# A change to a kernel

A Trainium2 kernel in raw Bass. Each change is traced through the code before it is run; then its result is given, and at the end why.

## The inputs

From the reference program:

~~~python
D_MODEL = 1024
BATCH = 1
SEQ = 512
DEPTH = 2
N_META = 16
CHUNK = 128
PAD = CHUNK - N_META
EPS = 1e-6
SSD_HEADS = 16
SSD_HEAD_DIM = 64
SSD_D_INNER = SSD_HEADS * SSD_HEAD_DIM
SSD_GROUPS = 2
SSD_HEADS_PER_GROUP = SSD_HEADS // SSD_GROUPS
SSD_STATE = 128
SSD_CONV = 4
SSD_CONV_CH = SSD_D_INNER + 2 * SSD_GROUPS * SSD_STATE
MLA_HEADS = 16
MLA_NOPE = 64
MLA_ROPE = 32
MLA_V = 64
MLA_Q_RANK = 384
MLA_KV_RANK = 256
ROPE_BASE = 10000.0
IN_SPLITS = (SSD_D_INNER, SSD_CONV_CH, SSD_HEADS, MLA_Q_RANK, MLA_KV_RANK, MLA_ROPE)
D_IN = sum(IN_SPLITS)
AB_WIDTH = SSD_D_INNER + MLA_HEADS * MLA_V
LRU_WIDTH = 1280
LRU_BLOCKS = 10
LRU_BLOCK = LRU_WIDTH // LRU_BLOCKS
LRU_CONV = 4
LRU_C = 8.0
D_FF = 4 * D_MODEL
N_EVEN = (DEPTH + 1) // 2
N_ODD = DEPTH // 2
kernel_name = 'hybrid_ssd_mla_rglru_sandwich_meta'
~~~

The reference program's inputs, by name, type and shape:

~~~text
x: float32 [1, 512, 1024]
meta_tokens: float32 [16, 1024]
mix_pre_g: float32 [2, 1024]
mix_post_g: float32 [2, 1024]
mlp_pre_g: float32 [2, 1024]
mlp_post_g: float32 [2, 1024]
w_up: float32 [2, 1024, 4096]
w_down: float32 [2, 4096, 1024]
w_in: float32 [1, 1024, 3248]
ssd_conv_w: float32 [1, 4, 1536]
ssd_conv_b: float32 [1, 1536]
ssd_dt_bias: float32 [1, 16]
ssd_a_log: float32 [1, 16]
ssd_d: float32 [1, 16]
ssd_norm_g: float32 [1, 1024]
mla_q_norm_g: float32 [1, 384]
mla_w_q_up: float32 [1, 384, 1536]
mla_kv_norm_g: float32 [1, 256]
mla_w_kv_up: float32 [1, 256, 2048]
w_out_ab: float32 [1, 2048, 1024]
rg_w_x: float32 [1, 1024, 1280]
rg_w_y: float32 [1, 1024, 1280]
rg_conv_w: float32 [1, 4, 1280]
rg_conv_b: float32 [1, 1280]
rg_w_a: float32 [1, 10, 128, 128]
rg_b_a: float32 [1, 1280]
rg_w_i: float32 [1, 10, 128, 128]
rg_b_i: float32 [1, 1280]
rg_lambda: float32 [1, 1280]
rg_w_out: float32 [1, 1280, 1024]
~~~

## The kernel

This version passes the check below. Parts that the changes do not touch are left out, as marked.

~~~python
from contextlib import ExitStack
import concourse.bass as bass
from concourse import mybir
F32 = mybir.dt.float32
F32R = mybir.dt.float32r
ACT = mybir.ActivationFunctionType
ALU = mybir.AluOpType
AX = mybir.AxisListType
P = 128
D = 1024
KT = D // P
SEQ = 512
META = 16
T = META + SEQ
# ... lines 15 to 17 left out
INNER = 1024
XBC = 1536
DT_COL = INNER + XBC
CQ_COL = DT_COL + 16
CKV_COL = CQ_COL + 384
KR_COL = CKV_COL + 256
HEADS = 16
# ... lines 25 to 30 left out
PACK_A = {"mix_pre_g": (0, 16), "mix_post_g": (16, 16), "mlp_pre_g": (32, 16), "mlp_post_g": (48, 16),
          "ssd_conv_w": (64, 48), "ssd_conv_b": (112, 12)}
PACK_B = {"ssd_norm_g": (0, 8), "mla_q_norm_g": (8, 3), "mla_kv_norm_g": (11, 2), "rg_conv_w": (13, 40),
          "rg_conv_b": (53, 10), "rg_b_a": (63, 10), "rg_b_i": (73, 10), "rg_lambda": (83, 10)}
ROWS_A, ROWS_B = 124, 93
CONSTS = 4 + 1 + len(PACK_A) + len(PACK_B) + 3
# ... lines 37 to 43 stand in the diff
for _n, _k, _, _ in STREAM:
    FIRST[_n] = _b
    _b += _k
BLOCKS = _b
_of = [row for row in STREAM for _ in range(row[1])]
def landed(b):
    return 16 * sum(_of[i][2] for i in range(b % 2, b + 1, 2))
# ... lines 51 to 63 stand in the diff
def build(nc, A, out):
    with ExitStack() as ctx:
        def sem(name):
            return ctx.enter_context(nc.semaphore(name))
        TB = 4 * T
        base = (nc.sbuf_base + 31) // 32 * 32
        def at(name, tile, shape, dt=F32, extra=0):
            return nc.alloc_sbuf_tensor_at(name, shape, dt, offset=base + tile * TB + extra)
        H = at("h_res", 0, [P, KT, T])
        RAW = at("w_raw", 8, [P, 2, 2048])
# ... lines 74 to 76 left out
        RS = at("rstd", Z0, [P, T])
        SQA = at("sq_sum", Z0 + 1, [P, T])
        SQT = at("sq_tmp", Z0 + 2, [P, 2, T])
        TMP = at("tmp", Z0 + 4, [P, 2, T])
        U0 = Z0 + 6
        UHI = at("u_hi", U0, [P, 16, T], F32R)
        ULO = at("u_lo", U0 + 16, [P, 16, T], F32R)
# ... lines 84 to 87 left out
        M = at("mix_out", M0, [P, KT, T])
# ... lines 89 to 93 left out
        CS = at("rope_cs", C0 + 1, [P, T])
        VA = at("vec_a", C0 + 2, [P, ROWS_A])
        VB = at("vec_b", C0 + 2, [P, ROWS_B], F32, 512)
        heads_in = at("heads_in", C0 + 2, [P, 2, HEADS], F32, 1024)
        expA = at("exp_a", C0 + 2, [P, HEADS], F32, 1152)
        dskip = at("d_skip", C0 + 2, [P, KT], F32, 1216)
        dtb = at("dt_bias", C0 + 2, [HEADS, 1], F32, 1248)
        cl = at("lru_c", C0 + 2, [P, LT], F32, 1280)
        eps = at("eps", C0 + 2, [P, 1], F32, 1600)
        LAM = at("lam_work", C0 + 2, [P, 4, LT], F32, 1440)
        assert base + (C0 + 4) * TB <= nc.sbuf_usable_end, (base, C0)
        XN = at("x_rows", U0, [P, 4, D])
        MN = at("meta_rows", U0 + 8, [META, D])
        PKA = at("pack_a", U0 + 10, [ROWS_A, P])
        PKB = at("pack_b", U0 + 10, [ROWS_B, P], F32, 512)
        C5 = at("latent_raw", U0, [P, 5, T])
        MISC = at("misc", U0 + 5, [P, T])
        CACC = at("conv_acc", U0 + 6, [P, 2, T])
# ... lines 112 to 117 stand in the diff
        DTC = at("dt_work", U0, [HEADS, 4, T])
        YT = at("ssd_y", U0 + 1, [P, KT, P])
        XS = at("ssd_chunk", U0 + 3, [P, 12, P])
        DTT = at("ssd_dt", U0 + 6, [P, 5, HEADS])
        DA = at("ssd_da", U0 + 6, [P, 5, HEADS], F32, 320)
        DTE = at("ssd_to_end", U0 + 6, [P, HEADS], F32, 640)
        CD = at("ssd_chunk_decay", U0 + 6, [P, HEADS], F32, 704)
        ACS = at("ssd_acs", U0 + 6, [P, HEADS], F32, 768)
        DAC = at("ssd_da_chunk", U0 + 6, [P, HEADS], F32, 832)
        MT = at("ssd_mt", U0 + 28, [P, HEADS, P])
        E = at("ssd_decay", A0, [P, HEADS, P])
        ER = at("ssd_exp", A0 + 4, [P, HEADS, P])
        HST = at("ssd_state", A0 + 8, [P, HEADS, VD])
        XDT = at("ssd_xdt", A0 + 10, [P, HEADS, VD])
        XDE = at("ssd_xde", A0 + 12, [P, HEADS, VD])
# ... lines 133 to 161 left out
        def sg(name):
            if name not in made:
                made[name] = ctx.enter_context(nc.semaphore(name))
            return made[name]
        def step(name, what):
            return sg(("pre_" if name.startswith("prep") else "norm_") + what)
        def g_tile(q, w, rows=slice(0, P)):
            return PS[rows, 2 * q:2 * q + 2, 0:w // 2]
        def two(ap):
            if len(ap.shape) == 3:
                return ap.rearrange("p o (h t) -> p (o h) t", h=2)
            return ap.rearrange("p (h t) -> p h t", h=2)
        def vec(name, j):
            if name in PACK_A:
                return VA[:, bass.ds(PACK_A[name][0] + j, 1)]
            return VB[:, bass.ds(PACK_B[name][0] + j, 1)]
# ... lines 178 to 203 left out
        def _(sp):
            for c in range(4):
                sp.dma_start(XN[:, c, :], A["x"][0, P * c:P * (c + 1), :]).then_inc(sg("x_landed"), 16)
            def wait_slot(b):
                sp.wait_ge(sg("w_hi_made"), b - 1)
                sp.wait_ge(sg("w_lo_made"), b - 1)
            def put(s, src, k=KT):
                m = src.shape[1]
# ... lines 212 to 238 stand in the diff
                landed_s = sg(f"w_landed_{s}")
                q = RAW[:, s, 0:768].rearrange("p (k h c) -> p k h c", k=3, h=2)
                kv = RAW[:, s, 768:1280].rearrange("p (v k h c) -> p v k h c", v=2, k=2, h=2)
                hs = bass.ds(pair * 2, 2)
                for k in range(3):
                    sp.dma_start(q[:, k, :, 0:96], wq[:, k, hs, :]).then_inc(landed_s, 16)
                    sp.dma_start(q[:, k, :, 96:112], wq[:, k, hs, 80:96]).then_inc(landed_s, 16)
                    sp.dma_start(q[:, k, :, 112:128], wq[:, k, hs, 64:80]).then_inc(landed_s, 16)
                for k in range(2):
                    for v in range(2):
                        sp.dma_start(kv[:, v, k], wkv[:, k, hs, VD * v:VD * (v + 1)]).then_inc(landed_s, 16)
            b0 = FIRST["att"]
            with sp.Fori(0, 4) as i:
                for s in range(2):
                    wait_slot(i * 2 + b0 + s)
                    put_heads((b0 + s) % 2, i * 2 + s)
            b0 = FIRST["wout"]
            with sp.Fori(0, 4) as i:
                for s in range(2):
                    wait_slot(i * 2 + b0 + s)
                    put((b0 + s) % 2, A["w_out_ab"][0, D * s:D * (s + 1), bass.ds(i * 256, 256)])
            def mlp(layer):
                b0 = FIRST[f"mlp{layer}"]
                for f in range(2):
                    with sp.Fori(0, 4) as i:
                        for s in range(2):
                            wait_slot(i * 2 + b0 + 16 * f + s)
                            put((b0 + s) % 2, A["w_up"][layer, :, bass.ds(i * 512 + DFF // 2 * f + 256 * s, 256)])
                    with sp.Fori(0, 4) as i:
                        for s in range(2):
                            wait_slot(i * 2 + b0 + 16 * f + 8 + s)
# ... lines 270 to 276 left out
            b0 = FIRST["lru"]
            names = ("rg_w_x", "rg_w_y")
            for s in range(2):
                wait_slot(b0 + s)
                put((b0 + s) % 2, A[names[s]][0, :, 0:256])
            sp.wait_ge(sg("fuse_term"), 2 * KT)
            for s in range(2):
                put_gates(s, s)
            with sp.Fori(1, LT // 2) as i:
                for s in range(2):
                    wait_slot(i * 2 + b0 + s)
                    put((b0 + s) % 2, A[names[s]][0, :, bass.ds(i * 256, 256)])
                for s in range(2):
                    sp.wait_ge(sg("gw_hi_made"), i * 2 + s - 1)
                    sp.wait_ge(sg("gw_lo_made"), i * 2 + s - 1)
                    put_gates(s, i * 2 + s)
            b0 = FIRST["rgo"]
            with sp.Fori(0, 4) as i:
                for s in range(2):
                    wait_slot(i * 2 + b0 + s)
                    put((b0 + s) % 2, A["rg_w_out"][0, :, bass.ds(i * 256 + P * s, P)], k=LT)
            mlp(1)
            for c in range(4):
                sp.wait_ge(sg("out_rows_act"), c + 1)
                sp.wait_ge(sg("out_rows_dve"), c + 1)
                sp.dma_start(out[0, P * c:P * (c + 1), :], OUTN[:, c, :]).then_inc(sg("out_stored"), 16)
            sp.wait_ge(sg("out_stored"), 64)
        @block.gpsimd
        def _(pool):
            pool.memset(ones[:, :], 1.0).then_inc(sg("ones_ready"), 1)
            pool.memset(eps[:, :], EPS).then_inc(sg("ones_ready"), 1)
            pool.memset(SQA[:, :], 0.0).then_inc(sg("sqa_zero"), 1)
            pool.sem_inc(sg("m_summed"), 2)
            def sums(first, n, c0):
                with pool.Fori(0, n // 2) as i:
                    for s in range(2):
                        pool.wait_ge(sg("m_squared"), i * 2 + first + s + 1)
                        pool.wait_ge(sg("m_summed"), i * 2 + first + s + 2)
                        pool.tensor_tensor(SQA[:, c0:T], SQA[:, c0:T], SQT[:, s, c0:T], ALU.add
                                           ).then_inc(sg("m_summed"), 1)
            def residual(u, c0):
                for k in range(KT):
                    pool.wait_ge(sg("fuse_term"), KT * u + k + 1)
                    pool.tensor_tensor(H[:, k, c0:T], H[:, k, c0:T], TMP[:, k % 2, c0:T], ALU.add
# ... lines 321 to 324 left out
            def squares_up(first, c0):
                with pool.Fori(0, 8) as i:
                    for s in range(2):
                        pool.wait_ge(sg("g_evac"), i * 2 + first + s + 3)
                        pool.tensor_tensor(SQT[:, s, c0:T], TMP[:, s, c0:T], TMP[:, s, c0:T], ALU.mult
                                           ).then_inc(sg("up_square"), 1)
            def ssd(c, it=None):
# ... lines 332 to 338 left out
                if c > 0:
                    pool.wait_ge(sg("ssd_cd"), v)
                    pool.wait_ge(sg("ssd_y_mm"), v)
                    pool.tensor_tensor(HST[:, :, :], HST[:, :, :], CD[:, :].unsqueeze(2).to_broadcast([P, HEADS, VD]),
                                       ALU.mult).then_inc(sg("ssd_state_decayed"), 1)
                pool.wait_ge(sg("ssd_y_out"), v)
                z = Z[:, :, bass.ds(t0, L)]
                pool.tensor_tensor(z, z, YT[:, :, 0:L], ALU.mult).then_inc(sg("ssd_y_done"), 1)
            pool.wait_ge(sg("sqa_zero"), 1)
            pool.memset(XRAW[:, :, 0:3], 0.0).then_inc(sg("halo_ready"), 1)
            pool.wait_ge(sg("d_skip_ready"), 2)
            pool.wait_ge(sg("z_ready"), 8)
# ... lines 351 to 355 left out
            pool.wait_ge(step("yn", "ss"), 5 + KT)
# ... lines 357 to 373 left out
            def lru_input_gated(j):
                for s in range(2):
                    pool.wait_ge(sg("lru_i"), j * 2 + (s + 2))
                    pool.tensor_tensor(IG[:, s, :], IG[:, s, :], LACC[:, s, :], ALU.mult).then_inc(sg("lru_ix"), 1)
# ... lines 378 to 389 left out
        def _(act):
            landed_c = sg("consts_landed")
            for name, dst in (("c_ident", ident), ("c_neg", neg), ("c_triu", triu), ("c_cs", CS)):
                act.dma_start(dst[:, :], A[name]).then_inc(landed_c, 16)
            act.dma_start(MN[:, :], A["meta_tokens"]).then_inc(landed_c, 16)
            for pack, dst in ((PACK_A, PKA), (PACK_B, PKB)):
                for name, (row, n) in pack.items():
                    src = A[name]
                    src = src.rearrange("a b c -> (a b c)") if len(src.shape) == 3 else src.rearrange("a b -> (a b)")
                    act.dma_start(dst[row:row + n, :], src.rearrange("(n p) -> n p", p=P)).then_inc(landed_c, 16)
            act.dma_start(heads_in[:, 0, :], A["ssd_a_log"].to_broadcast([P, HEADS])).then_inc(landed_c, 16)
            act.dma_start(heads_in[:, 1, :], A["ssd_d"].to_broadcast([P, HEADS])).then_inc(landed_c, 16)
            act.dma_start(dtb[:, :], A["ssd_dt_bias"].rearrange("a b -> b a"), allow_slow_non_contiguous=True
                          ).then_inc(landed_c, 16)
            def split(b, i=0, turns=1):
                at_b = placed(b, i, turns)
                if at_b:
                    s, n, landed_at, free_at = at_b
                    act.wait_ge(sg(f"w_landed_{s}"), landed_at)
                    act.wait_ge(sg("w_used"), free_at)
                    act.activation(WHI[:, s, 0:n], RAW[:, s, 0:n], ACT.Copy).then_inc(sg("w_hi_made"), 1)
            for tau in range(5):
                t0, L = CHUNKS[tau]
                act.wait_ge(sg("x_turned"), 2 * tau + 1)
                act.copy(H[:, 0:4, t0:t0 + L], PS[:, 4 + 2 * tau % 4, :].rearrange("p (k t) -> p k t", k=4)[:, :, 0:L]
                         ).then_inc(sg("x_in_act"), 1)
            split(0)
            split(1)
            def prep(u, name, layer, c0, after):
                name_u, t = f"prep{u}", KT * u
                for k in range(KT):
                    if after:
                        act.wait_ge(sg("fuse_h"), t - KT + k + 1)
                    act.activation(AHI[:, k, c0:T], H[:, k, c0:T], ACT.Identity, scale=vec(name, KT * layer + k)
                                   ).then_inc(step(name_u, "hi"), 1)
# ... lines 425 to 428 left out
                act.activation(two(RS[:, c0:T]), g_tile(2, T - c0), ACT.Sqrt, scale=1.0 / D, bias=eps[:, :]).then_inc(step(name_u, "root"), 1)
            act.wait_ge(sg("vecs_ready"), 2)
            act.wait_ge(sg("x_in_act"), 5)
            act.wait_ge(sg("x_in_dve"), 5)
            act.wait_ge(sg("ones_ready"), 2)
# ... lines 434 to 479 stand in the diff
                act.wait_ge(sg(f"{name}_step"), 2)
                act.activation(x[:, 2, :], x[:, 1, :], ACT.Exp).then_inc(sg(f"{name}_act"), 1)
# ... lines 482 to 487 stand in the diff
                t0, L, v = chunk(c, it)
                act.wait_ge(sg("ssd_r_mm"), v)
                if c > 0:
                    act.wait_ge(sg("ssd_y_mm"), v - 1)
# ... lines 492 to 502 left out
                if ahead:
# ... lines 504 to 506 left out
                    stage(META if c == 0 else it * P + (META + P), P)
            act.wait_ge(sg("xbc_ready"), 12)
            act.wait_ge(sg("k_rope"), 1)
            act.wait_ge(sg("dt_turned"), 1)
            stage(0, META)
            ssd(0)
            with act.Fori(0, 3) as it:
# ... lines 514 to 520 stand in the diff
                        act.copy(KB[rows, s, h, :], KRS[64:96, :]).then_inc(sg("k_rope_placed"), 1)
            act.activation(ident_r[:, :], ident[:, :], ACT.Copy).then_inc(sg("mask_r"), 1)
            act.activation(neg_r[:, :], neg[:, :], ACT.Copy).then_inc(sg("mask_r"), 1)
            def keys_out(i, s):
                act.wait_ge(sg("tile_done"), i * 6 + (3 * s + DONE["att"] + 3))
                act.copy(two(KB[0:64, s, 0, :]), g_tile(3, T, slice(0, 64))).then_inc(sg("k_first"), 1)
                act.copy(two(KB[0:64, s, 1, :]), g_tile(3, T, slice(64, 128))).then_inc(sg("k_ready"), 1)
            def values_out(i, s):
                act.wait_ge(sg("w_used"), i * 2 + (s + FIRST["att"] + 3))
# ... lines 530 to 533 left out
            def att_high(i, s):
                act.wait_ge(sg("o_mm"), i * 20 + (10 * s + 10))
                act.activation(UHI[:, bass.ds(i * 2 + (s + KT), 1), META:T], PS[:, 4 + s:5 + s, :], ACT.Copy
# ... lines 537 to 566 left out
            def square(t, m, s, c0, i):
                act.wait_ge(sg("g_evac"), i * 2 + t + s + 3)
# ... lines 569 to 584 left out
            def post_root(u, c0):
                act.wait_ge(sg("fuse_ss"), u + 1)
                act.activation(two(RP[:, c0:T]), g_tile(2, T - c0), ACT.Sqrt, scale=1.0 / D, bias=eps[:, :]).then_inc(sg("fuse_root"), 1)
            def mlp(layer, c0):
                b0, t0 = FIRST[f"mlp{layer}"], G_FIRST[f"mlp{layer}"]
                for f in range(2):
                    with act.Fori(0, 4) as i:
                        for s in range(2):
                            for q in range(2):
                                n = i * 4 + 2 * s + q
                                act.wait_ge(sg("g_evac"), n + t0 + 24 * f + 3)
# ... lines 596 to 618 left out
            def lru_tap3(i, s):
                if not isinstance(i, int) or i > 0:
                    act.wait_ge(sg("lru_ix"), i * 2 + (s - 1))
                act.wait_ge(sg("g_evac"), i * 4 + s + t_lru + 3)
                act.activation(LACC[:, s, :], LRAW[:, s, 3:T + 3], ACT.Identity, scale=vec("rg_conv_w", i * 2 + s + 30),
                               bias=vec("rg_conv_b", i * 2 + s)).then_inc(sg("lconv_tap3"), 1)
# ... lines 625 to 627 left out
            def lru_gates(i):
                for s in range(2):
# ... lines 630 to 633 left out
                    act.activation(two(IG[:, s, :]), g_tile(3, T), ACT.Sigmoid, bias=vec("rg_b_i", n)).then_inc(sg("lru_i"), 1)
# ... lines 635 to 644 left out
            def lru_roots(j):
                for s in range(2):
                    act.wait_ge(sg("lru_q"), j * 2 + (s + 1))
                    act.activation(TH[:, s, :], TH[:, s, :], ACT.Sqrt, scale=-1.0).then_inc(sg("lru_root"), 1)
            def lru_gelu(j):
                for s in range(2):
                    act.wait_ge(sg("g_evac"), j * 4 + (s + 2 + t_lru + 3))
# ... lines 652 to 696 left out
        def _(pe):
            pe.sem_inc(sg("w_used"), 2)
            pe.wait_ge(sg("consts_landed"), 16 * CONSTS)
            for tau in range(5):
# ... lines 701 to 703 left out
                for j in range(2):
                    if tau >= 2:
                        pe.wait_ge(sg("x_in_dve" if j else "x_in_act"), tau - 1)
                    for k in range(4):
                        cols = slice(P * (4 * j + k), P * (4 * j + k + 1))
                        src = XN[:, tau - 1, cols] if tau else MN[:, cols]
# ... lines 710 to 714 left out
            def sum_squares(name, n, c0=0):
                w = (T - c0) // 2
                t, _ = BEFORE[name]
                for k in range(n):
                    pe.wait_ge(step(name, "sq"), t + k + 1)
                    for h in range(2):
                        mm = pe.matmul(PS[:, 4 + h, 0:w], ones[:, :], SQT[:, k % 2, c0 + h * w:c0 + (h + 1) * w],
                                       start=(k == 0), stop=(k == n - 1))
                    mm.then_inc(step(name, "ss"), 1)
            def product(q, ks, weight, x, c0=0, first=True, last=True, banks=None):
                w = (T - c0) // 2
                for k in ks:
                    (whi, wlo), (xhi, xlo) = weight(k), x(k)
                    for p, (a, b) in enumerate(((whi, xhi), (whi, xlo), (wlo, xhi))):
# ... lines 729 to 736 left out
            def weights(s, m, width=256, ks=KT, base=0):
                def get(k):
                    c = base + k % ks * width + m * P
                    return WHI[:, s, c:c + P], WLO[:, s, c:c + P]
                return get
# ... lines 742 to 751 stand in the diff
                w = (T - c0) // 2
                before, _ = BEFORE[name]
                take(b)
                pe.wait_ge(sg("g_evac"), t + 2)
                if before:
                    pe.wait_ge(sg("fuse_root"), BEFORE[name][1])
                for k in range(KT):
# ... lines 759 to 763 left out
                    pe.wait_ge(step(name, "lo"), before + k + 1)
                    for q in range(2):
                        mm = product(q, [k], weights(b % 2, q), normed, c0, first=(k == 0), last=(k == KT - 1))
                        if k == KT - 1:
# ... lines 768 to 781 stand in the diff
                t0, L = CHUNKS[tau]
                mm = pe.transpose(PS[0:L, 7, HEADS * tau:HEADS * (tau + 1)], DTC[:, 0, t0:t0 + L],
                                  ident[0:HEADS, 0:HEADS])
            mm.then_inc(sg("dt_turned"), 1)
            def decay_sums(c, it, v_before):
# ... lines 787 to 790 left out
                for h in range(HEADS):
# ... lines 792 to 841 left out
            pe.wait_ge(step("kvn", "lo"), 5)
# ... lines 843 to 958 left out
            def down(b, t, c0, i, ready=None):
                for s in range(2):
# ... lines 961 to 964 left out
                    for q in range(2):
                        if s == 0:
                            pe.wait_ge(sg("g_evac"), i * 2 + t + q + 1)
# ... lines 968 to 979 left out
            def mlp(layer, c0):
                b0, t0 = FIRST[f"mlp{layer}"], G_FIRST[f"mlp{layer}"]
# ... lines 982 to 993 left out
            down(FIRST["wout"], G_FIRST["wout"], 0, 0, lambda: (pe.wait_ge(sg("att_lo"), 8), pe.wait_ge(sg("meta_lo"), 8)))
# ... lines 995 to 999 left out
            b0, t0 = FIRST["lru"], G_FIRST["lru"]
            def lru_turn(i):
                if isinstance(i, int):
                    first_block("prep2", b0, t0)
                    pe.wait_ge(step("prep2", "root"), 3)
# ... lines 1005 to 1007 left out
                for s in range(2):
                    pe.wait_ge(sg("g_evac"), i * 4 + t0 + 2 + s + 1)
# ... lines 1010 to 1026 left out
            for ks in (range(LT - 2), range(LT - 2, LT)):
                for s in range(2):
                    if ks[0] == 0:
                        take(b + s)
                        pe.wait_ge(sg("g_evac"), t + s + 1)
# ... lines 1032 to 1037 left out
            with pe.Fori(1, 4) as i:
                for s in range(2):
                    take(b + s, i)
                    pe.wait_ge(sg("g_evac"), i * 2 + t + s + 1)
# ... lines 1042 to 1058 left out
        def _(dve):
            dve.sem_inc(sg("g_evac"), 2)
            def split(b, i=0, turns=1):
                at_b = placed(b, i, turns)
                if at_b:
                    s, n, _, free_at = at_b
                    dve.wait_ge(sg("w_hi_made"), free_at)
                    dve.tensor_tensor(WLO[:, s, 0:n], RAW[:, s, 0:n], WHI[:, s, 0:n].bitcast(F32), ALU.subtract
                                      ).then_inc(sg("w_lo_made"), 1)
# ... lines 1068 to 1084 left out
            def rstd(name, dst, c0=0):
                root, n = (step(name, "root"), BEFORE[name][1] + 1) if name in BEFORE else (sg("fuse_root"), int(name[4:]) + 1)
                dve.wait_ge(root, n)
                dve.reciprocal(dst[:, c0:T], dst[:, c0:T]).then_inc(sg("rstd_made"), 1)
                rstd.made += 1
                dve.wait_ge(sg("rstd_made"), rstd.made)
            rstd.made = 0
            def low_part(u, k, name, layer, c0):
                dve.wait_ge(step(f"prep{u}", "hi"), KT * u + k + 1)
                dve.scalar_tensor_tensor(out=ALO[:, k, c0:T], in0=H[:, k, c0:T], scalar=vec(name, KT * layer + k),
                                         in1=AHI[:, k, c0:T].bitcast(F32), op0=ALU.mult, op1=ALU.subtract
                                         ).then_inc(step(f"prep{u}", "lo"), 1)
# ... lines 1097 to 1099 left out
            rstd("prep0", RS)
            def tile_out(dst, q, c0=0, rows=slice(0, P)):
                return dve.tensor_tensor(two(dst), g_tile(q, T - c0, rows), two(RS[rows, c0:T]), ALU.mult)
            def done(stage, q, block_no, i, per_i, tiles_i):
                if q == 0:
                    dve.wait_ge(sg("tile_done"), i * tiles_i + DONE[stage] + block_no + 1)
                else:
                    dve.wait_ge(sg("w_used"), i * per_i + FIRST[stage] + block_no + 3)
            def taps(x, acc, weight, m, names, n, own):
                dve.wait_ge(sg(names[3]), n)
                dve.wait_ge(sg("g_evac"), own)
                for j in range(3):
                    dve.scalar_tensor_tensor(out=acc, in0=x[:, j:T + j], scalar=vec(weight, m(j)), in1=acc,
                                             op0=ALU.mult, op1=ALU.add).then_inc(sg(names[j]), 1)
                    if j < 2:
# ... lines 1115 to 1165 stand in the diff
                first().then_inc(step, 1)
                dve.wait_ge(step, 1)
                dve.scalar_tensor_tensor(out=x1, in0=x0, scalar=-1.0, in1=x0, op0=ALU.mult, op1=ALU.min
                                         ).then_inc(step, 1)
                dve.wait_ge(done_act, 1)
                dve.tensor_scalar(x1, e, 1.0, None, ALU.add).then_inc(step, 1)
                dve.wait_ge(done_act, 2)
                dve.wait_ge(step, 3)
                dve.tensor_scalar(x1, x1, -1.0, 1e-30, ALU.add, ALU.max).then_inc(step, 1)
                dve.wait_ge(step, 4)
                dve.reciprocal(x1, x1).then_inc(step, 1)
                dve.tensor_tensor(ln, ln, e, ALU.mult).then_inc(step, 1)
                dve.wait_ge(step, 6)
                dve.tensor_tensor(ln, ln, x1, ALU.mult).then_inc(step, 1)
                dve.wait_ge(step, 7)
                dve.tensor_scalar(x1, e, -0.5, 1.0, ALU.mult, ALU.add).then_inc(step, 1)
                dve.wait_ge(step, 8)
                dve.tensor_tensor(x1, x1, e, ALU.mult).then_inc(step, 1)
                dve.wait_ge(step, 9)
                dve.tensor_tensor(ln, ln, x1, ALU.max).then_inc(step, 1)
                dve.wait_ge(step, 10)
# ... lines 1187 to 1193 stand in the diff
            dve.tensor_copy(DTT[0:META, 0, :], turned[0:META, 0, :]).then_inc(sg("dt_rows"), 1)
            dve.tensor_copy(DTT[:, 1:5, :], turned[:, 1:5, :]).then_inc(sg("dt_rows"), 1)
            dve.wait_ge(sg("dt_rows"), 2)
            dve.scalar_tensor_tensor(out=DA[0:META, 0, :], in0=DTT[0:META, 0, :], scalar=-1.0, in1=expA[0:META, :],
                                     op0=ALU.mult, op1=ALU.mult).then_inc(sg("da_rows"), 1)
            dve.scalar_tensor_tensor(out=DA[:, 1:5, :], in0=DTT[:, 1:5, :], scalar=-1.0,
                                     in1=expA[:, :].unsqueeze(1).to_broadcast([P, 4, HEADS]),
                                     op0=ALU.mult, op1=ALU.mult).then_inc(sg("da_rows"), 1)
# ... lines 1202 to 1207 left out
            def ssd(c, it=None, ahead=True):
                t0, L, v = chunk(c, it)
                tau = slice(0, 1) if c == 0 else bass.ds(it + 1, 1)
                rows = slice(0, L)
                dve.wait_ge(sg("ssd_cb_mm"), v)
                dve.tensor_copy(ACS[rows, :], PS[rows, 6, 0:HEADS]).then_inc(sg("ssd_acs"), 1)
                dve.tensor_tensor(CBM[rows, :, 0:L],
                                  PS[rows, 6, P:3 * P].rearrange("p (g l) -> p g l", g=2)[:, :, 0:L],
                                  triu[rows, 0:L].unsqueeze(1).to_broadcast([L, 2, L]), ALU.mult).then_inc(sg("ssd_cb"), 1)
# ... lines 1217 to 1237 left out
                dve.tensor_tensor(XDT[rows, :, :].rearrange("p (b h) d -> p b h d", b=2), heads_of(PS[rows, 4:6, :]),
                                  dtt.unsqueeze(3).to_broadcast([L, 2, 8, VD]), ALU.mult).then_inc(sg("ssd_xdt"), 1)
# ... lines 1240 to 1247 left out
                dve.tensor_tensor(XDE[rows, :, :], XDT[rows, :, :], DTE[rows, :].unsqueeze(2).to_broadcast([L, HEADS, VD]),
                                  ALU.mult).then_inc(sg("ssd_xde"), 1)
# ... lines 1250 to 1252 left out
                dve.tensor_tensor(yt, PS[:, 6:8, :].rearrange("p b (j l) -> p b j l", j=4)[:, :, :, 0:L], yt, ALU.add
# ... lines 1254 to 1258 left out
                else:
                    dve.wait_ge(sg("ssd_state_decayed"), v - 1)
                    dve.tensor_tensor(hst, heads_of(PS[:, 4:6, :]), hst, ALU.add).then_inc(sg("ssd_state"), 1)
            stage_decay(0, slice(0, 1))
            ssd(0)
            with dve.Fori(0, 3) as it:
                ssd(1, it)
# ... lines 1266 to 1272 stand in the diff
                                         op0=ALU.mult, op1=ALU.mult).then_inc(sg("q_ready"), 1)
            def turn_out(before):
                _, n, u = before
                _, L, _ = unit(n)
# ... lines 1277 to 1282 left out
            def normalise(i, s, n):
# ... lines 1284 to 1288 left out
                dve.tensor_scalar(PR[0:L, n % 2, 0:w], PR[0:L, n % 2, 0:w], SUM[0:L, n % 2, :], None, ALU.mult
# ... lines 1290 to 1332 left out
            def out_tile(m, q, c0, add):
                dst, src = two(M[:, bass.ds(m, 1), c0:T]), g_tile(q, T - c0)
# ... lines 1335 to 1337 left out
            def outputs(stage, b, td, c0, uniform, add=False):
                n = 4 if uniform else 3
                def turn(i):
                    split(b + 2, i, n)
                    dve.wait_ge(sg("tile_done"), i + DONE[stage] + td + 1)
                    out_tile(i * 2, 0, c0, add).then_inc(sg("g_evac"), 1)
                    dve.wait_ge(sg("w_used"), i * 2 + b + 2 + 2)
                    out_tile(i * 2 + 1, 1, c0, add).then_inc(sg("g_evac"), 1)
# ... lines 1346 to 1350 left out
            def fuse(u, post, pre, layer, pre_layer, t_end, c0):
                rstd(f"fuse{u}", RP, c0)
                dve.wait_ge(sg("g_evac"), t_end + 2)
                for k in range(KT + 1):
                    if k < KT:
                        if k >= 2:
                            dve.wait_ge(sg("fuse_h"), KT * u + k - 1)
                        dve.scalar_tensor_tensor(out=TMP[:, k % 2, c0:T], in0=M[:, k, c0:T],
                                                 scalar=vec(post, KT * layer + k), in1=RP[:, c0:T],
                                                 op0=ALU.mult, op1=ALU.mult).then_inc(sg("fuse_term"), 1)
# ... lines 1361 to 1364 left out
            def mlp(layer, c0):
                b0, first = FIRST[f"mlp{layer}"], 32 * layer
                stage = f"mlp{layer}"
                for f in range(2):
                    with dve.Fori(0, 4) as i:
                        for s in range(2):
                            for q in range(2):
                                n = i * 4 + 2 * s + q
                                if q == 0:
                                    dve.wait_ge(sg("tile_done"), i * 2 + DONE[stage] + 12 * f + s + 1)
                                else:
                                    dve.wait_ge(sg("w_used"), i * 2 + b0 + 16 * f + s + 3)
                                dve.scalar_tensor_tensor(out=two(TMP[:, q, c0:T]), in0=g_tile(q, T - c0), scalar=0.0,
                                                         in1=two(RS[:, c0:T]), op0=ALU.max, op1=ALU.mult
                                                         ).then_inc(sg("g_evac"), 1)
# ... lines 1380 to 1385 left out
            def up_low(n, q, c0, first):
                dve.wait_ge(sg("up_square"), n + first + 1)
                dve.wait_ge(sg("up_hi"), n + first + 1)
                dve.tensor_tensor(ULO[:, bass.ds(n, 1), c0:T], SQT[:, q:q + 1, c0:T],
                                  UHI[:, bass.ds(n, 1), c0:T].bitcast(F32), ALU.subtract).then_inc(sg("up_lo"), 1)
# ... lines 1391 to 1396 left out
            dve.tensor_scalar(cl[:, :], LAM[:, 0, :], -8.0, None, ALU.mult).then_inc(sg("lru_c"), 1)
# ... lines 1398 to 1400 left out
            def lru_conv(i, s):
                if s == 0:
                    dve.wait_ge(sg("tile_done"), i * 2 + DONE["lru"] + 1)
                else:
                    dve.wait_ge(sg("w_used"), i * 2 + b_lru + 3)
                tile_out(LRAW[:, s, 3:T + 3], s).then_inc(sg("g_evac"), 1)
                taps(LRAW[:, s, :], LACC[:, s, :], "rg_conv_w", lambda j: i * 2 + (s + 10 * j), lnames, i * 2 + s + 1,
                     i * 4 + s + t_lru + 3)
            def lru_gate_out(i, s):
                if s == 0:
                    dve.wait_ge(sg("tile_done"), i * 2 + DONE["lru"] + 2)
                else:
                    dve.wait_ge(sg("w_used"), i * 2 + b_lru + 4)
                tile_out(GATE[:, bass.ds(i * 2 + s, 1), :], s).then_inc(sg("g_evac"), 1)
            def lru_expm1(j):
                for s in range(2):
                    dve.wait_ge(sg("lru_th"), j * 2 + (s + 1))
                    dve.wait_ge(sg("lru_a2"), j * 2 + (s + 1))
                    dve.scalar_tensor_tensor(out=TH[:, s, :], in0=A2[:, s, :], scalar=1.0, in1=TH[:, s, :],
                                             op0=ALU.add, op1=ALU.mult).then_inc(sg("lru_q"), 1)
# ... lines 1421 to 1467 left out
                    out_tile(i * 2 + s, s, META, False).then_inc(sg("g_evac"), 1)
# ... lines 1469 to 1502 left out
~~~

## The check

Each version is built for the chip and then run in the instruction-level simulator with its race detector on. The run must end, and the outputs must be finite and agree with the reference within bounds. A version can fail by a data race, a semaphore race, a deadlock, NaN or inf, wrong values, a read of memory that it has not written, or a refusal by the build. The simulator fills memory that was never written with NaN and refuses most reads of bytes that still belong to an earlier tile. The race detector takes semaphore waits and drains, with what follows from them, as order. Queue order serves between TensorE's matmuls and transposes, except in the row-tile case below; on another engine it does not order a compute instruction's write after an earlier compute instruction's read, whatever the distance. It also counts as data races, when nothing orders them, two engines on one PSUM bank and 32-partition quadrant, reads included; two matmuls from different row tiles of one tiling mode into one bank and quadrant; and two Pool instructions in which different Q7 cores both read or both write the same 16 partitions, the cores being counted from each operand's start partition. A wait on an engine's compute instruction covers its earlier compute instructions. Most reads of SBUF or PSUM bytes last written under another tensor's name are refused, padding included.

## Change 1, to the kernel above

~~~diff
--- before.py
+++ after.py
@@ -37,7 +37,7 @@
 BEFORE = {"qn": (0, 0), "kvn": (3, 1), "yn": (5, 2), "prep0": (0, 0), "prep1": (KT, 1), "prep2": (2 * KT, 2),
           "prep3": (3 * KT, 3)}
 DT_STEPS = 11
-STREAM = [("win", 10, 1, 2048), ("cq", 1, 1, 2048), ("misc", 1, 5, 2048), ("ckv", 1, 1, 2048),
+STREAM = [("cq", 1, 1, 2048), ("misc", 1, 5, 2048), ("ckv", 1, 1, 2048), ("win", 10, 1, 2048),
           ("att", 8, 13, 1280), ("wout", 8, 1, 2048), ("mlp0", 32, 1, 2048),
           ("lru", 10, 1, 2048), ("rgo", 8, 1, 1280), ("mlp1", 32, 1, 2048)]
 FIRST, _b = {}, 0
@@ -51,13 +51,13 @@
 def floats(b):
     return _of[b][3]
 G_FIRST, _t = {}, 0
-for _n, _k in [("win", 20), ("cq", 2), ("misc", 2), ("ckv", 2), ("wout", 8), ("mlp0", 48), ("lru", 20),
+for _n, _k in [("cq", 2), ("misc", 2), ("ckv", 2), ("win", 20), ("wout", 8), ("mlp0", 48), ("lru", 20),
                ("rgo", 8), ("mlp1", 48)]:
     G_FIRST[_n] = _t
     _t += _k
 DONE = {}
 _t = 0
-for _n, _k in [("win", 10), ("cq", 1), ("misc", 1), ("ckv", 1), ("att", 24), ("wout", 4), ("mlp0", 24),
+for _n, _k in [("cq", 1), ("misc", 1), ("ckv", 1), ("win", 10), ("att", 24), ("wout", 4), ("mlp0", 24),
                ("lru", 10), ("rgo", 0), ("mlp1", 24)]:
     DONE[_n] = _t
     _t += _k
@@ -112,6 +112,7 @@
         Z = at("z_gate", U0 + 8, [P, KT, T])
         XC = at("xbc_conv", U0 + 16, [P, 12, T])
         XRAW = at("conv_in", U0 + 28, [P, 2, T + 3])
+        RL = at("rstd_latent", U0 + 31, [P, T])
         LHI = at("latent_hi", M0, [P, 5, T], F32R)
         LLO = at("latent_lo", M0 + 5, [P, 5, T], F32R)
         KRS = at("k_rope", C0 + 3, [P, T])
@@ -212,27 +213,23 @@
                 sp.dma_start(RAW[:, s, 0:k * m].rearrange("p (k m) -> p k m", k=k),
                              src.rearrange("(k p) m -> p k m", p=P)).then_inc(sg(f"w_landed_{s}"), 16)
             w_in = A["w_in"][0]
-            for s in range(2):
-                put(s, w_in[:, INNER + 256 * s:INNER + 256 * (s + 1)])
-            with sp.Fori(1, 3) as i:
-                for s in range(2):
-                    wait_slot(i * 2 + s)
-                    put(s, w_in[:, bass.ds(i * 512 + INNER + 256 * s, 256)])
-            with sp.Fori(0, 2) as i:
-                for s in range(2):
-                    wait_slot(i * 2 + 6 + s)
-                    put(s, w_in[:, bass.ds(i * 512 + 256 * s, 256)])
-            wait_slot(FIRST["cq"])
-            put(FIRST["cq"] % 2, w_in[:, CQ_COL:CQ_COL + 256])
-            b = FIRST["misc"]
-            wait_slot(b)
-            slot = RAW[:, b % 2, :].rearrange("p (k m) -> p k m", k=KT)
+            put(0, w_in[:, CQ_COL:CQ_COL + 256])
+            slot = RAW[:, 1, :].rearrange("p (k m) -> p k m", k=KT)
             for dst, src, n in [(0, CQ_COL + 256, P), (P, DT_COL, HEADS), (P + 64, KR_COL, ROPE),
                                 (P + 96, KR_COL + ROPE // 2, ROPE // 2), (P + 112, KR_COL, ROPE // 2)]:
                 sp.dma_start(slot[:, :, dst:dst + n], w_in[:, src:src + n].rearrange("(k p) m -> p k m", p=P)
-                             ).then_inc(sg(f"w_landed_{b % 2}"), 16)
+                             ).then_inc(sg("w_landed_1"), 16)
             wait_slot(FIRST["ckv"])
-            put(FIRST["ckv"] % 2, w_in[:, CKV_COL:CKV_COL + 256])
+            put(0, w_in[:, CKV_COL:CKV_COL + 256])
+            b0 = FIRST["win"]
+            with sp.Fori(0, 3) as i:
+                for s in range(2):
+                    wait_slot(i * 2 + b0 + s)
+                    put((b0 + s) % 2, w_in[:, bass.ds(i * 512 + INNER + 256 * s, 256)])
+            with sp.Fori(0, 2) as i:
+                for s in range(2):
+                    wait_slot(i * 2 + b0 + 6 + s)
+                    put((b0 + s) % 2, w_in[:, bass.ds(i * 512 + 256 * s, 256)])
             wq = A["mla_w_q_up"][0].rearrange("(k p) (h c) -> p k h c", p=P, h=HEADS)
             wkv = A["mla_w_kv_up"][0].rearrange("(k p) (h c) -> p k h c", p=P, h=HEADS)
             def put_heads(s, pair):
@@ -434,46 +431,41 @@
             prep(0, "mix_pre_g", 0, 0, False)
             act.wait_ge(sg("halo_ready"), 1)
             def conv_tap3(m, q):
-                act.wait_ge(sg("g_evac"), m + 3)
+                act.wait_ge(sg("g_evac"), m + G_FIRST["win"] + 3)
                 act.activation(CACC[:, q, :], XRAW[:, q, 3:T + 3], ACT.Identity, scale=vec("ssd_conv_w", m + 36),
                                bias=vec("ssd_conv_b", m)).then_inc(sg("conv_tap3"), 1)
             def conv_silu(m, q):
                 act.wait_ge(sg("conv_tap2"), m + 1)
                 act.activation(XC[:, bass.ds(m, 1), :], CACC[:, q:q + 1, :], ACT.Silu).then_inc(sg("xbc_ready"), 1)
-            with act.Fori(0, 3) as i:
-                for s in range(2):
-                    m = i * 4 + 2 * s
-                    conv_tap3(m, 0)
-                    conv_silu(m, 0)
-                    conv_tap3(m + 1, 1)
-                    split(s + 2, i, 3)
-                    conv_silu(m + 1, 1)
-            with act.Fori(0, 2) as i:
-                for s in range(2):
-                    for q in range(2):
-                        act.wait_ge(sg("g_evac"), i * 4 + 2 * s + q + 12 + 3)
-                        zt = Z[:, bass.ds(i * 4 + 2 * s + q, 1), :]
-                        act.activation(zt, zt, ACT.Silu).then_inc(sg("z_ready"), 1)
-                        if q == 1:
-                            split(s + 8, i, 2)
-            for b in range(12, 15):
-                split(b)
-            def norm_split(name, src, n, width, dst):
+            def conv_block(i, s, turns=1):
+                m = i * 4 + 2 * s
+                conv_tap3(m, 0)
+                conv_silu(m, 0)
+                conv_tap3(m + 1, 1)
+                split(FIRST["win"] + 2 + s, i, turns)
+                conv_silu(m + 1, 1)
+            def norm_split(name, src, n, width, dst, rstd=RL):
                 t, _ = BEFORE[name]
                 for k in range(n):
                     if k >= 2:
                         act.wait_ge(step(name, "ss"), t + k - 1)
                     act.activation(SQT[:, k % 2, :], src(k), ACT.Square).then_inc(step(name, "sq"), 1)
                 act.wait_ge(step(name, "ss"), t + n)
-                act.activation(two(RS[:, :]), g_tile(2, T), ACT.Sqrt, scale=1.0 / width, bias=eps[:, :]).then_inc(step(name, "root"), 1)
+                act.activation(two(rstd[:, :]), g_tile(2, T), ACT.Sqrt, scale=1.0 / width, bias=eps[:, :]).then_inc(step(name, "root"), 1)
                 for k in range(n):
                     act.wait_ge(step(name, "full"), t + k + 1)
                     act.activation(dst(k), TMP[:, k % 2, :], ACT.Copy).then_inc(step(name, "hi"), 1)
-            act.wait_ge(sg("g_evac"), 26 + 2)
+            for b in (2, 3, 4):
+                split(b)
+            conv_block(0, 0)
             norm_split("qn", lambda k: C5[:, k, :], 3, QRANK, lambda k: LHI[:, k, :])
+            conv_block(0, 1)
             norm_split("kvn", lambda k: C5[:, 3 + k, :], 2, KVRANK, lambda k: LHI[:, 3 + k, :])
             act.wait_ge(sg("k_rope_terms"), 1)
             act.copy(TMP[64:96, 1, :], TMP[96:128, 0, :]).then_inc(sg("k_rope_moved"), 1)
+            with act.Fori(1, 3) as i:
+                for s in range(2):
+                    conv_block(i, s, 3)
             act.wait_ge(landed_c, 16 * CONSTS)
             act.activation(expA[:, :], heads_in[:, 0, :], ACT.Exp).then_inc(sg("exp_a"), 1)
             def softplus_parts(name, x):
@@ -482,6 +474,11 @@
                 act.wait_ge(sg(f"{name}_step"), 3)
                 act.activation(x[:, 3, :], x[:, 1, :], ACT.Ln).then_inc(sg(f"{name}_act"), 1)
             softplus_parts("dt", DTC)
+            for n in range(8):
+                act.wait_ge(sg("g_evac"), G_FIRST["win"] + 12 + n + 3)
+                act.activation(Z[:, n, :], Z[:, n, :], ACT.Silu).then_inc(sg("z_ready"), 1)
+                if n % 2:
+                    split(FIRST["win"] + 8 + n // 2)
             def stage(t0, L):
                 act.copy(XS[:, :, 0:L], XC[:, :, bass.ds(t0, L)]).then_inc(sg("ssd_staged"), 1)
             def ssd(c, it=None, ahead=True):
@@ -514,7 +511,7 @@
                 ssd(1, it)
             ssd(1, 3, ahead=False)
             act.wait_ge(sg("ssd_y_done"), 5)
-            norm_split("yn", lambda k: Z[:, k, :], KT, INNER, lambda k: UHI[:, k, :])
+            norm_split("yn", lambda k: Z[:, k, :], KT, INNER, lambda k: UHI[:, k, :], RS)
             for s in range(2):
                 for h in range(2):
                     for rows in (slice(64, 96), slice(96, 128)):
@@ -742,10 +739,12 @@
             def stream_of(hi, lo, base=0):
                 return lambda k: (hi[:, base + k, :], lo[:, base + k, :])
             normed = stream_of(AHI, ALO)
-            def two_tiles(b, t, i=0, c0=0, per=4):
+            def two_tiles(b, t, i=0, c0=0, per=4, between=None):
                 take(b, i)
                 pe.wait_ge(sg("g_evac"), i * per + t + 1)
                 product(0, range(KT), weights(b % 2, 0), normed, c0).then_inc(sg("tile_done"), 1)
+                if between:
+                    between()
                 pe.wait_ge(sg("g_evac"), i * per + t + 2)
                 product(1, range(KT), weights(b % 2, 1), normed, c0).then_inc(sg("w_used"), 1)
             def first_block(name, b, t, c0=0):
@@ -768,14 +767,18 @@
                             mm.then_inc(sg("w_used" if q else "tile_done"), 1)
             first_block("prep0", 0, 0)
             two_tiles(1, 2)
-            with pe.Fori(1, 5) as i:
-                for s in range(2):
-                    two_tiles(s, 2 * s, i)
-            for name in ("cq", "misc", "ckv"):
-                two_tiles(FIRST[name], G_FIRST[name])
-            sum_squares("qn", 3)
-            pe.wait_ge(step("qn", "root"), 1)
-            sum_squares("kvn", 2)
+            two_tiles(2, 4)
+            b, t = FIRST["win"], G_FIRST["win"]
+            two_tiles(b, t)
+            two_tiles(b + 1, t + 2, between=lambda: sum_squares("qn", 3))
+            def sum_kv():
+                pe.wait_ge(step("qn", "root"), 1)
+                sum_squares("kvn", 2)
+            two_tiles(b + 2, t + 4, between=sum_kv)
+            two_tiles(b + 3, t + 6)
+            with pe.Fori(2, 5) as i:
+                for s in range(2):
+                    two_tiles(b + s, t + 2 * s, i)
             pe.wait_ge(sg("dt_step"), DT_STEPS)
             pe.wait_ge(step("kvn", "root"), 2)
             for tau in range(5):
@@ -1115,51 +1118,19 @@
                         dve.wait_ge(sg(names[j]), n)
             dve.wait_ge(sg("halo_ready"), 1)
             names = ["conv_tap0", "conv_tap1", "conv_tap2", "conv_tap3"]
-            with dve.Fori(0, 3) as i:
-                for s in range(2):
-                    for q in range(2):
-                        m = i * 4 + 2 * s + q
-                        done("win", q, s, i, 2, 2)
-                        tile_out(XRAW[:, q, 3:T + 3], q).then_inc(sg("g_evac"), 1)
-                        if q == 1:
-                            split(s + 2, i, 3)
-                        taps(XRAW[:, q, :], CACC[:, q, :], "ssd_conv_w", lambda j: m + 12 * j, names, m + 1, m + 3)
-            with dve.Fori(0, 2) as i:
-                for s in range(2):
-                    for q in range(2):
-                        done("win", q, 6 + s, i, 2, 2)
-                        tile_out(Z[:, bass.ds(i * 4 + 2 * s + q, 1), :], q).then_inc(sg("g_evac"), 1)
-                        if q == 1:
-                            split(s + 8, i, 2)
-            outs = [C5[:, 0, :], C5[:, 1, :], C5[:, 2, :], MISC[:, :], C5[:, 3, :], C5[:, 4, :]]
-            for n, stage in enumerate(("cq", "misc", "ckv")):
-                for q in range(2):
-                    done(stage, q, 0, 0, 0, 0)
-                    tile_out(outs[2 * n + q], q).then_inc(sg("g_evac"), 1)
-                    if q == 1:
-                        split(12 + n)
-            def norm_split(name, src, g, n, hi, lo):
-                rstd(name, RS)
+            def norm_split(name, src, g, n, hi, lo, mean_root=RL):
+                rstd(name, mean_root)
                 t, _ = BEFORE[name]
                 for k in range(n + 1):
                     if k < n:
                         if k >= 2:
                             dve.wait_ge(step(name, "lo"), t + k - 1)
-                        dve.scalar_tensor_tensor(out=TMP[:, k % 2, :], in0=src(k), scalar=vec(g, k), in1=RS[:, :],
+                        dve.scalar_tensor_tensor(out=TMP[:, k % 2, :], in0=src(k), scalar=vec(g, k), in1=mean_root[:, :],
                                                  op0=ALU.mult, op1=ALU.mult).then_inc(step(name, "full"), 1)
                     if k:
                         dve.wait_ge(step(name, "hi"), t + k)
                         dve.tensor_tensor(lo(k - 1), TMP[:, (k - 1) % 2, :], hi(k - 1).bitcast(F32), ALU.subtract
                                           ).then_inc(step(name, "lo"), 1)
-            dve.wait_ge(sg("g_evac"), 28)
-            norm_split("qn", lambda k: C5[:, k, :], "mla_q_norm_g", 3,
-                       lambda k: LHI[:, k, :], lambda k: LLO[:, k, :])
-            norm_split("kvn", lambda k: C5[:, 3 + k, :], "mla_kv_norm_g", 2,
-                       lambda k: LHI[:, 3 + k, :], lambda k: LLO[:, 3 + k, :])
-            dve.wait_ge(step("kvn", "lo"), 5)
-            dve.tensor_tensor(TMP[64:128, 0, :], MISC[64:128, :], CS[64:128, :], ALU.mult).then_inc(sg("k_rope_terms"), 1)
-            dve.wait_ge(sg("k_rope_moved"), 1)
-            dve.tensor_tensor(KRS[64:96, :], TMP[64:96, 0, :], TMP[64:96, 1, :], ALU.add).then_inc(sg("k_rope"), 1)
             def softplus(name, x, first):
                 step, done_act = sg(f"{name}_step"), sg(f"{name}_act")
                 x0, x1, e, ln = (x[:, j, :] for j in range(4))
@@ -1187,7 +1158,40 @@
                 dve.scalar_tensor_tensor(out=x0, in0=x0, scalar=0.0, in1=ln, op0=ALU.max, op1=ALU.add
                                          ).then_inc(step, 1)
                 dve.wait_ge(step, DT_STEPS)
+            outs = [C5[:, 0, :], C5[:, 1, :], C5[:, 2, :], MISC[:, :], C5[:, 3, :], C5[:, 4, :]]
+            for n, stage in enumerate(("cq", "misc", "ckv")):
+                for q in range(2):
+                    done(stage, q, 0, 0, 0, 0)
+                    tile_out(outs[2 * n + q], q).then_inc(sg("g_evac"), 1)
+                split(2 + n)
+            def conv_block(i, s, turns=1):
+                for q in range(2):
+                    m = i * 4 + 2 * s + q
+                    done("win", q, s, i, 2, 2)
+                    tile_out(XRAW[:, q, 3:T + 3], q).then_inc(sg("g_evac"), 1)
+                    if q == 1:
+                        split(FIRST["win"] + 2 + s, i, turns)
+                    taps(XRAW[:, q, :], CACC[:, q, :], "ssd_conv_w", lambda j: m + 12 * j, names, m + 1,
+                         m + G_FIRST["win"] + 3)
+            conv_block(0, 0)
+            norm_split("qn", lambda k: C5[:, k, :], "mla_q_norm_g", 3,
+                       lambda k: LHI[:, k, :], lambda k: LLO[:, k, :])
+            conv_block(0, 1)
+            norm_split("kvn", lambda k: C5[:, 3 + k, :], "mla_kv_norm_g", 2,
+                       lambda k: LHI[:, 3 + k, :], lambda k: LLO[:, 3 + k, :])
+            dve.wait_ge(step("kvn", "lo"), 5)
+            dve.tensor_tensor(TMP[64:128, 0, :], MISC[64:128, :], CS[64:128, :], ALU.mult).then_inc(sg("k_rope_terms"), 1)
+            dve.wait_ge(sg("k_rope_moved"), 1)
+            dve.tensor_tensor(KRS[64:96, :], TMP[64:96, 0, :], TMP[64:96, 1, :], ALU.add).then_inc(sg("k_rope"), 1)
+            with dve.Fori(1, 3) as i:
+                for s in range(2):
+                    conv_block(i, s, 3)
             softplus("dt", DTC, lambda: dve.tensor_scalar(DTC[:, 0, :], MISC[0:HEADS, :], dtb[:, :], None, ALU.add))
+            for n in range(8):
+                done("win", n % 2, 6 + n // 2, 0, 0, 0)
+                tile_out(Z[:, n, :], n % 2).then_inc(sg("g_evac"), 1)
+                if n % 2:
+                    split(FIRST["win"] + 8 + n // 2)
             dve.wait_ge(sg("dt_turned"), 1)
             dve.wait_ge(sg("exp_a"), 1)
             turned = PS[:, 7, 0:5 * HEADS].rearrange("p (c h) -> p c h", c=5)
@@ -1266,7 +1270,7 @@
             ssd(1, 3, ahead=False)
             dve.wait_ge(sg("ssd_y_done"), 5)
             norm_split("yn", lambda k: Z[:, k, :], "ssd_norm_g", KT,
-                       lambda k: UHI[:, k, :], lambda k: ULO[:, k, :])
+                       lambda k: UHI[:, k, :], lambda k: ULO[:, k, :], RS)
             def queries_out(i, s, h):
                 dve.wait_ge(sg("tile_done"), i * 6 + (3 * s + DONE["att"] + h + 1))
                 dve.scalar_tensor_tensor(out=two(QB[:, s, h, :]), in0=g_tile(3, T), scalar=SCALE, in1=two(CS[:, :]),
~~~

### Trace

1. The hunks in order.
 - `STREAM`: order becomes cq, misc, ckv, win. `FIRST` is cq 0, misc 1, ckv 2, win 3, att 13.
 - `G_FIRST`: cq 0, misc 2, ckv 4, win 6. `DONE`: cq 0, misc 1, ckv 2, win 3.
 - New tensor `RL` at `U0 + 31`, shape [P, T].
 - SP: loads cq into RAW slot 0, misc into slot 1 by five partial DMAs, ckv into slot 0, then win in two loops.
 - ACT: `conv_block`, `norm_split` with an `rstd` argument, splits 2 to 4, conv blocks interleaved with the latent norms, and the z silu unrolled.
 - ACT yn: `norm_split` now names `RS`.
 - PE: `two_tiles` gains `between`; banks 4 and 5 are summed between two tiles of a win block.
 - DVE: latent evacuation first, then the conv blocks, norms, softplus and z tiles.
 - DVE yn: names `RS`.

2. Stream numbers. `landed(1)` is 16*5 = 80, matching the five misc DMAs. `landed(3)` is 80+16 = 96. `landed(2)` is 16+16 = 32. The ten win blocks are 3 to 12, so att still starts at 13. SP win block 3+2i+s goes to slot `(b0 + s) % 2`, which is 1 for s=0 and 0 for s=1, matching block parity. The totals before att are unchanged: 26 tiles and 13 blocks.

3. Slot reuse on SP. `wait_slot(2)` asks `w_hi_made` >= 1 and `w_lo_made` >= 1, meaning block 0 has been read out of RAW by both engines. The first win trip, block 3, asks for 2 (block 1 done), a middle one, block 7, asks for 6, and the last, block 12, for 11. Those counts are right. `placed` is left out, so the consumer's landed thresholds for loop turns cannot be checked here.

4. Who writes the RAW bytes that the misc split reads? The list is
 `(0, CQ_COL + 256, P), (P, DT_COL, HEADS), (P + 64, KR_COL, ROPE), (P + 96, ..., ROPE // 2), (P + 112, KR_COL, ROPE // 2)`.
 With P=128, HEADS=16, ROPE=32, the columns written in each of the eight k rows of 256 are 0–127, 128–143, 192–223, 224–239 and 240–255. Columns 144–191 are not named: 48 floats per k, 384 floats per partition.

5. Does anything fill those columns earlier? In the removed code misc was block 11 in slot 1 (`b % 2`), and earlier win blocks had filled all 2048 floats of that slot through `put`, so the gap held stale finite weights under the same name `w_raw`. Now SP issues `put(0, ...)` for cq and then writes misc into `RAW[:, 1, :]` as the very first use of slot 1. The next full write of slot 1 is block 3, behind `wait_slot(3)`, which requires the hi and lo splits of block 1 to be finished. So no `put` covers the gap before the split. The printed Pool memsets early in the program go to `ones`, `eps`, `SQA` and `XRAW`; the diff adds none for RAW. A write under another name would not serve either, since such bytes are refused.

6. Does the split read the gap? `STREAM` gives misc a float count of 2048. ACT's `split(1)` does `act.activation(WHI[:, s, 0:n], RAW[:, s, 0:n], ACT.Copy)`. The computation of n inside `placed` is left out, but `floats(b)` returns `_of[b][3]`, which is 2048 here, and the product needs the whole span: `weights(1, 1)` takes `c = k * 256 + 128` through `c + P`, hence columns 128–255 of every k, including 144–191. Thus the gap is read by ACT as input, again by DVE in the subtract into `WLO`, and the copied result by PE as stationary weights. This read happens on every schedule.

7. Are the values harmless downstream? The gap gives output partitions 16–63 of the misc second tile, evacuated by `tile_out(outs[3], 1)` into all of MISC. Later reads are `MISC[0:HEADS, :]` and `MISC[64:128, :]`, so those rows are not used for results. A matmul output partition depends only on its own stationary column, since, as the Trainium skill's TensorE page states, a matmul is `lhsT.T @ rhs`. The NaN would therefore probably not reach the final outputs; that does not undo the read in step 6, which meets never-written bytes at the copy itself.

8. PE interleave. `two_tiles(b + 1, t + 2, between=...)` runs tile 0, then waits for the qn squares. ACT supplies them after `conv_block(0, 0)`, which needs only block 3's two tiles, both issued earlier. For the second, `sum_kv` waits for qn's root; ACT reaches the kvn squares after `conv_block(0, 1)`, needing block 4's second tile, which precedes block 5 on PE. Splits 5 and 6 inside those conv blocks depend on `w_used` from blocks 3 and 4. No cycle appears in the printed waits.

9. Evacuation counts. DVE starts `g_evac` at 2; six latent tiles make 8; the first conv tile makes 9. `conv_tap3(0)` waits for 0+6+3 = 9, m=11 for 20, and z n=7 for 6+12+7+3 = 28. The removed ACT wait of 28 before qn is covered by waits for 9 and 10 in `conv_block(0, 0)`, after all C5 tiles. `done("win", 1, 0, 0, 2, 2)` waits for `w_used` >= 6, which is 2 plus blocks 0 to 3. All agree.

10. `RL` space. TB is 2112 bytes. XRAW takes 2*531*4 = 4248 bytes from `U0 + 28`, ending 24 bytes into tile 30; RL begins at tile 31. MT, at 8192 bytes, reaches into RL and is used in the later SSD, after both latent norms. ULO ends at `U0 + 32`, so RL adds no extent. ACT writes all of RL by Sqrt before the DVE reciprocal. RS stays intact for tile evacuations, the reason for the separate name.

11. Weighing. Counts, slots and interleave close where printed. The certain fault is the first split of block 1: it reads columns 144–191 of each k in RAW slot 1, which nothing has written since the reordering. It comes early, before any result. NaN on the way is its consequence, but the uninitialised read is the cause. The expected failure is a read of never-written memory.

Verdict before the run: it reads memory that it has not written, or goes out of bounds (chance of passing: 4 in 100).

### Result

The version read memory that it had not written, or went out of bounds.

~~~text
RuntimeError: Attempt to read data for sbuf tensor w_raw_50 (id: 7) accessed memory that's partially uninitialized
~~~

## Trying a fix

Steps 4 to 6 already found it: `w_raw_50` in the message is `RAW`, and its partially uninitialised part is columns 144–191 of each k in slot 1, read by `split(1)`. A repair must land finite data there before that split. Widening the `DT_COL` piece from 16 to 64 columns does so and keeps five DMAs.

~~~diff
--- before.py
+++ after.py
@@ -216,5 +216,5 @@
             put(0, w_in[:, CQ_COL:CQ_COL + 256])
             slot = RAW[:, 1, :].rearrange("p (k m) -> p k m", k=KT)
-            for dst, src, n in [(0, CQ_COL + 256, P), (P, DT_COL, HEADS), (P + 64, KR_COL, ROPE),
+            for dst, src, n in [(0, CQ_COL + 256, P), (P, DT_COL, 64), (P + 64, KR_COL, ROPE),
                                 (P + 96, KR_COL + ROPE // 2, ROPE // 2), (P + 112, KR_COL, ROPE // 2)]:
                 sp.dma_start(slot[:, :, dst:dst + n], w_in[:, src:src + n].rearrange("(k p) m -> p k m", p=P)
~~~

The second piece now fills columns 128–191 and the third starts at 192, so all 256 columns of each k are written without overlap. The source columns `DT_COL` to `DT_COL + 63` lie inside `w_in`. `landed(1)` stays 80. Output rows 16–63 of `MISC` become finite and stay unused. The risk left is a fault that the early stop hid: left-out `placed` thresholds, or an overlap of `LHI` at `M0` with operands still in use. Chance of passing: 80 in 100.

The patched version passed the check.

The run confirms that the 48 added columns close the read and that no further fault in this check was hidden behind it; the patched version was not run on a chip. The patch cures the fault without any new wait, and costs 48 more columns per k in one load. A memset of the gap, with a wait before `split(1)`, should do as well. The forecast's doubts about `placed` and `M0` were guesses at left-out lines.

## Why change 1 failed

The rule comes from the check: a read like this copy's, of memory that was never written, is refused, whether or not its result is used later. Before the change misc was block 11. The `put` calls of earlier win blocks had by then filled all 2048 floats of slot 1 under the same name, so the columns that the five DMAs skip held finite old weights.

On a chip the stale columns would reach only MISC partitions 16 to 63, which the printed readers, `MISC[0:HEADS, :]` and `MISC[64:128, :]`, skip; so by the code only the checker objects (not run).

The trace in hindsight. The verdict before the run was right. Steps 4 to 6 decided it, and they hold. Step 6 relied on `placed`, left out, for n; the result is consistent with n = 2048. Steps 3 and 8 also rest on left-out lines, and the pass of the patched version supports them.

To carry over. When a reordering makes a partly written buffer slot the first one used, list the columns its DMAs write against the span the next instruction reads, because earlier full writes may have been filling the gap.
